# A change to a kernel

A Trainium2 kernel in raw Bass. Each change is traced through the code before it is run; then its result is given, and at the end why.

## The inputs

From the reference program:

~~~python
D_MODEL = 2048
BATCH = 1
SEQ = 256
DEPTH = 2
N_EVEN = (DEPTH + 1) // 2
N_ODD = DEPTH // 2
MIX_WIDTH = D_MODEL
A_HEAD_DIM = 128
A_WIDTH = D_MODEL // 2
A_HEADS = A_WIDTH // A_HEAD_DIM
MOBA_BLOCK = 256
MOBA_TOPK = 3
MOBA_Q_CHUNK = 32
B_WIDTH = MIX_WIDTH - A_WIDTH
B_CONV = 3
AB_IN = 3 * A_WIDTH + 3 * B_WIDTH
C_WIDTH = D_MODEL // 2
C_BLOCKS = 8
C_BLOCK_DIM = C_WIDTH // C_BLOCKS
C_CONV = 4
RG_C = 8.0
D_WIDTH = MIX_WIDTH - C_WIDTH
D_HEADS = 4
D_HEAD_DIM = D_WIDTH // D_HEADS
MLSTM_CHUNK = 64
CD_IN = 2 * C_WIDTH + 4 * D_WIDTH + 2 * D_HEADS
FFN_HIDDEN = -(-8 * D_MODEL // (3 * 256)) * 256
EPS = 1e-6
NEG_INF = -1e30
kernel_name = "hybrid_moba_conv_rglru_mlstm_adaln"
_drawn_inputs = setup_inputs
def setup_inputs(seed: int = 0) -> dict:
    key = jax.random.key(seed)
    ks = jax.random.split(key, 24)
    f32 = jnp.float32
    D = D_MODEL
    def nrm(k, shape, scale):
        return jax.random.normal(k, shape, f32) * scale
    i_b = nrm(ks[13], (N_ODD, D_HEADS), 0.1)
    f_b = jnp.linspace(3.0, 6.0, D_HEADS, dtype=f32)[None, :] + nrm(ks[14], (N_ODD, D_HEADS), 0.1)
    u = jax.random.uniform(ks[21], (N_ODD, C_WIDTH), f32, 0.9, 0.999)
    a0 = u ** (1.0 / RG_C)
    return {
        "x": nrm(ks[0], (BATCH, SEQ, D), 1.0),
        "c": nrm(ks[1], (BATCH, D), 1.0),
        "mod_w": nrm(ks[2], (DEPTH, D, 6 * D), 0.5 * D ** -0.5),
        "mod_b": nrm(ks[3], (DEPTH, 6 * D), 0.02),
        "norm_mix_g": 1.0 + nrm(ks[4], (DEPTH, D), 0.02),
        "norm_ffn_g": 1.0 + nrm(ks[5], (DEPTH, D), 0.02),
        "ffn_w1": nrm(ks[6], (DEPTH, D, FFN_HIDDEN), D ** -0.5),
        "ffn_w3": nrm(ks[7], (DEPTH, D, FFN_HIDDEN), D ** -0.5),
        "ffn_w2": nrm(ks[8], (DEPTH, FFN_HIDDEN, D), FFN_HIDDEN ** -0.5),
        "ab_w_in": nrm(ks[9], (N_EVEN, D, AB_IN), D ** -0.5),
        "ab_conv_w": nrm(ks[10], (N_EVEN, B_CONV, B_WIDTH), B_CONV ** -0.5),
        "ab_w_out": nrm(ks[11], (N_EVEN, MIX_WIDTH, D), MIX_WIDTH ** -0.5),
        "cd_w_in": nrm(ks[12], (N_ODD, D, CD_IN), D ** -0.5),
        "cd_gate_b": jnp.concatenate([i_b, f_b], axis=-1),
        "rg_conv_w": nrm(ks[15], (N_ODD, C_CONV, C_WIDTH), C_CONV ** -0.5),
        "rg_conv_b": nrm(ks[16], (N_ODD, C_WIDTH), 0.02),
        "rg_wa": nrm(ks[17], (N_ODD, C_BLOCKS, C_BLOCK_DIM, C_BLOCK_DIM), C_BLOCK_DIM ** -0.5),
        "rg_ba": nrm(ks[18], (N_ODD, C_WIDTH), 0.02),
        "rg_wx": nrm(ks[19], (N_ODD, C_BLOCKS, C_BLOCK_DIM, C_BLOCK_DIM), C_BLOCK_DIM ** -0.5),
        "rg_bx": nrm(ks[20], (N_ODD, C_WIDTH), 0.02),
        "rg_lambda": jnp.log(a0) - jnp.log1p(-a0),
        "cd_w_out": nrm(ks[22], (N_ODD, MIX_WIDTH, D), MIX_WIDTH ** -0.5),
        "final_norm_g": 1.0 + nrm(ks[23], (D,), 0.02),
    }
def setup_inputs(seed=0):
    import zlib
    import numpy as np
    out = dict(_drawn_inputs(seed))
    spreads = {}
    factors = {'rg_conv_b': 5.088, 'rg_ba': 64.0, 'rg_bx': 33.057, 'final_norm_g': 8.226}
    for name, (base, spread) in spreads.items():
        noise = np.random.default_rng([zlib.crc32(name.encode()), seed]).standard_normal(out[name].shape)
        drawn = base * np.exp(spread * noise) if base else spread * noise
        out[name] = __import__('jax').numpy.asarray(drawn.astype(out[name].dtype))
    for name, factor in factors.items():
        out[name] = (out[name] * factor).astype(out[name].dtype)
    return out
~~~

## The kernel

This version passes the check below. Parts that the changes do not touch are left out, as marked.

~~~python
from contextlib import ExitStack
import concourse.bass as bass
from concourse import mybir
F32 = mybir.dt.float32
F32R = mybir.dt.float32r
ALU = mybir.AluOpType
ACT = mybir.ActivationFunctionType
AX = mybir.AxisListType
P = 128
T = 256
D = 2048
KD = D // P
FFN = 5632
KF = FFN // P
# ... lines 15 to 17 left out
CHUNK_K = 2
GROUP = 4
RING = 4
MOD_GROUPS = 48
MOD_CHUNKS = KD // CHUNK_K
# ... lines 23 to 36 left out
class Gemm:
# ... lines 38 to 40 left out
        self.before = after if not drained else None
# ... lines 42 to 46 left out
    def parts(self):
# ... lines 48 to 51 left out
    def offset(self, half):
        return (half * self.n) % RING
    def quads(self, i, half):
        return self.quad0 + i * (self.n // 2) + (half * self.n - self.offset(half)) // RING
    def tiles(self, i, half):
        return self.tile0 + i * (2 * GROUP) + half * GROUP
    def groups(self, i, half):
        m = self.m(i)
        inside = half * (m // 2)
        if isinstance(i, int):
            return self.group0 + sum(self.mods[:i]) + inside
        lo = self.loop[0]
        return self.group0 + sum(self.mods[:lo]) + (i - lo) * m + inside
    def mod_chunk(self, i, half, j):
        m = self.m(i)
        if m == 1 and self.begins and isinstance(i, int) and i == 0:
            return (0, j) if half else None
        if m == 1 and j % 2 == 1:
            return 0, half * 4 + j // 2
        if m == 2 and j < MOD_CHUNKS:
            return 0, j
        if m == 4 and j < 8:
            return 0, j
        if m == 4 and 12 <= j < 20:
            return 1, j - 12
        return None
# ... lines 78 to 94 left out
        before = i - 1 if isinstance(i, int) else self.loop[0] - 1
        return (self, i - 1, 1), self.carries(before, 1)
def plan():
    ab = Gemm("store", KD, [1, 1, 1, 2, 2, 2], loop=(1, 3), fed=0)
    ab_out = Gemm("residual", KD, [2, 1], after=ab, fed=1)
    up0 = Gemm("swiglu", KD, [1] * 11, loop=(2, 11), after=ab_out, drained=True, fed=2)
    down0 = Gemm("residual", KF, [4, 2], after=up0)
    cd = Gemm("store", KD, [1] * 6, after=down0, drained=True, fed=3)
    cd_out = Gemm("residual", KD, [1, 1], after=cd, fed=4)
    up1 = Gemm("swiglu", KD, [1, 1, 1] + [0] * 8, loop=(4, 11), after=cd_out, drained=True, fed=5)
    down1 = Gemm("residual", KF, [0, 0], after=up1)
# ... lines 106 to 110 left out
def trunk(nc, x_t, weights, mod_weights, vectors, tables, distances, futures, gate_b, rg_w, out_t):
    ab, ab_out, up0, down0, cd, cd_out, up1, down1 = plan()
    gemms = (ab, ab_out, up0, down0, cd, cd_out, up1, down1)
    with ExitStack() as ctx:
        def sb(name, shape, dt=F32):
            return ctx.enter_context(nc.sbuf_tensor(name, shape, dt))
        def sem(name):
            return ctx.enter_context(nc.semaphore(name))
        raw = sb("raw", [P, RING, CHUNK_K, GROUP * P])
        high = sb("high", [P, RING, CHUNK_K, GROUP * P], F32R)
        low = sb("low", [P, RING, CHUNK_K, GROUP * P], F32R)
        mod_raw = sb("mod_raw", [P, RING, CHUNK_K, GROUP * P])
        mod_acc = sb("mod_acc", [P, CHUNK_K, GROUP * P])
        mod = sb("mod", [P, 4 * MOD_GROUPS])
        x = sb("x", [P, KD, T])
        acts = sb("acts", [P, KD, 2, T], F32R)
        cross = sb("cross", [P, GROUP, T])
        summed = sb("summed", [P, GROUP, T])
# ... lines 129 to 133 left out
        gates_w = sb("gates_w", [P, KD, 2, 8], F32R)
        small = sb("small", [P, 97])
# ... lines 136 to 139 left out
        bank = [ctx.enter_context(nc.psum_tensor(f"bank{b}", [P, 512], F32)) for b in range(8)]
        raw_landed = [sem(f"raw_landed{s}") for s in range(RING)]
        mod_landed = [sem(f"mod_landed{s}") for s in range(RING)]
# ... lines 143 to 146 left out
        futures_landed = sem("futures_landed")
        out_landed = sem("out_landed")
        high_ready = sem("high_ready")
        low_ready = sem("low_ready")
        low_ready_pool = sem("low_ready_pool")
# ... lines 152 to 154 left out
        tile_out = sem("tile_out")
# ... lines 156 to 163 left out
        mod_added = sem("mod_added")
        mod_folded = sem("mod_folded")
# ... lines 166 to 169 left out
        normed_ready = sem("normed_ready")
        feed_high = sem("feed_high")
# ... lines 172 to 190 left out
        gates_copied = sem("gates_copied")
        gates_summed = sem("gates_summed")
        gates_rows = sem("gates_rows")
        f_rows = sem("f_rows")
# ... lines 195 to 200 left out
        a_stored = sem("a_stored")
# ... lines 202 to 206 left out
        rg_sigmoid = sem("rg_sigmoid")
# ... lines 208 to 226 left out
        def t(name):
            a, b = TABLES[name]
            return tab[:, a:b]
        ident, ones, mean = t("ident"), t("ones")[:, 0:P], t("mean")
# ... lines 231 to 236 stand in the diff
        rms, inv_rms = mixer[:, 32], mixer[:, 33:34]
        x_view = x_t.rearrange("(j p) t -> p j t", p=P)
        out_view = out_t.rearrange("(j p) t -> p j t", p=P)
        def mod_part(layer, part):
            c = (layer * 6 + part) * KD
            return mod[:, c:c + KD]
        def shift_column(gm, k):
            n, layer, part = norms[gm]
            c = k // GROUP * 8 + GROUP + k % GROUP if n == 0 else (layer * 6 + part) * KD + k
            return mod[:, c:c + 1]
        def tiles(a, b):
            return mixer[:, a:b, :]
# ... lines 249 to 274 left out
        final_norm = 4
        def chunk_low(gm, i, half, j):
            jj = j + gm.offset(half)
            q = gm.quads(i, half) + jj // RING
            return low_ready_pool if jj % 2 else low_ready, q * (RING // 2) + jj % RING // 2 + 1
        RESIDUALS = {ab_out: 0, down0: 1, cd_out: 2, down1: 3}
        def residual_tile(gm, i, half, f):
            return RESIDUALS[gm] * KD + i * 8 + half * GROUP + f
        def prefilled(gm):
            return gm in norms and gm is not ab
        def is_drained(gm, i, half):
            return gm in RESIDUALS and (i, half) == (gm.bodies - 1, 1)
        def fed_by(gm, i, half):
# ... lines 288 to 293 stand in the diff
            return bank[4 * (1 - half) + n]
        def head_bank(h, n):
            half, first = ((1, 0), (0, 0), (0, 2), (1, 0))[h]
            return idle(half, first + n)
        block = ctx.enter_context(nc.Block())
        @block.sync
        def _(sp):
            def load_raw(gm, i, half, j):
                jj = j + gm.offset(half)
                g = gm.quads(i, half) * RING + jj
                s, count = chunk_low(gm, i, half, j)
                wait(sp, s, count - RING // 2)
                sp.dma_start(raw[:, jj % RING], weights[bass.ds(g, 1)].rearrange(
                    "g p (k n) -> p (g k) n", k=CHUNK_K)).then_inc(raw_landed[jj % RING], 16)
            def load_mod(group, j):
                g = group * MOD_CHUNKS + j
                wait(sp, mod_added, g - RING + 1)
                sp.dma_start(mod_raw[:, j % RING], mod_weights[bass.ds(g, 1)].rearrange(
                    "g p (k n) -> p (g k) n", k=CHUNK_K)).then_inc(mod_landed[j % RING], 16)
            sp.dma_start(vec[:], vectors).then_inc(vectors_landed, 16)
            for j in range(MOD_CHUNKS):
                load_mod(0, j)
            sp.dma_start(tab[:], tables).then_inc(tables_landed, 16)
            sp.dma_start(gate_flat[:, 0:384], distances).then_inc(tables_landed, 16)
            sp.dma_start(gbias[:], gate_b).then_inc(tables_landed, 16)
            sp.dma_start(x[:], x_view).then_inc(x_landed, 16)
            def first_half():
                for q in range(4):
                    if q:
                        for j in range(MOD_CHUNKS):
                            load_mod(2 * q, j)
                    for j in (2 * q, 2 * q + 1):
                        load_raw(ab, 0, 0, j)
                    for j in range(MOD_CHUNKS):
                        load_mod(2 * q + 1, j)
            def body(gm, i):
                for half in range(2):
                    if gm is ab and isinstance(i, int) and (i, half) == (0, 0):
# ... lines 332 to 346 stand in the diff
                        body(gm, part)
# ... lines 348 to 374 stand in the diff
                        body(gm, part)
                    else:
                        with pool.Fori(*part) as i:
                            body(gm, i)
        @block.scalar
        def _(act):
# ... lines 381 to 385 left out
            def split_high(gm, i, half, j):
                jj = j + gm.offset(half)
                q = gm.quads(i, half)
                act.wait_ge(raw_landed[jj % RING], q * 16 + 16 * (jj // RING + 1))
                wait(act, chunk_used, q * RING + jj - RING + 1)
                nc.scalar.activation(high[:, jj % RING], raw[:, jj % RING], ACT.Copy).then_inc(high_ready, 1)
            def copy_cross(gm, i, half, f):
                wait(act, tile_out, gm.tiles(i, half) + f - GROUP + 1)
                nc.scalar.copy(cross[:, f], bank[4 * half + f][:, T:2 * T]).then_inc(cross_copied, 1)
            def after_tile(gm, i, half, f):
                if gm.kind == "swiglu" and half == 0:
                    act.wait_ge(tile_out, gm.tiles(i, 0) + f + 1)
# ... lines 398 to 403 left out
                elif gm.kind == "residual":
                    n = residual_tile(gm, i, half, f)
                    act.wait_ge(x_updated, n + 1)
                    if n % KD < 2:
                        act.wait_ge(square_sum, n // KD + 1)
                    else:
                        act.wait_ge(squares_added, n // KD * (KD - 1) + n % KD - 1)
                    nc.scalar.activation(square[:, n % 2], x[:, n % KD], ACT.Square).then_inc(x_squared, 1)
            def first_half():
                for q in range(4):
                    for j in (2 * q, 2 * q + 1):
                        split_high(ab, 0, 0, j)
                    for j in (2 * q, 2 * q + 1):
                        feed(ab, j)
            def body(gm, i):
                for half in range(2):
                    before, _ = gm.previous(i, half)
# ... lines 421 to 424 left out
                    for j in range(gm.n):
# ... lines 426 to 431 left out
                        if before and 2 <= j < 2 + GROUP:
                            if j == 2:
                                act.wait_ge(chunk_used, gm.quads(i, half) * RING + gm.offset(half))
# ... lines 435 to 439 left out
                        if gm is cd_out and first and j == 5:
                            act.wait_ge(tile_out, cd_out.tile0)
# ... lines 442 to 458 left out
            def drain(gm, following=None):
# ... lines 460 to 464 left out
                for f in range(GROUP):
                    if f < GROUP - 1:
                        act.wait_ge(tile_multiplied, RESIDUALS[gm] * (GROUP - 1) + f + 1)
                    else:
                        act.wait_ge(chunk_used, (gm.quad0 + gm.bodies * gm.n // 2) * RING)
# ... lines 470 to 473 left out
            def root(n):
                act.wait_ge(square_sum, n + 1)
                nc.scalar.activation(rms, square_bank(n)[:, 0:T], ACT.Sqrt,
                                     bias=small[:, 95:96]).then_inc(rms_ready, 1)
            def feed(gm, j):
                if gm in norms:
                    for k in (2 * j, 2 * j + 1):
                        act.wait_ge(normed_ready, norms[gm][0] * KD + k + 1)
                        nc.scalar.activation(acts[:, k, 0], mixer[:, k], ACT.Identity,
                                             bias=shift_column(gm, k)).then_inc(feed_high, 1)
                else:
                    if j >= 4:
                        act.wait_ge(*((conv_ready, 1 if j < 6 else 2) if gm is ab_out
                                      else (mlstm_y_ready, 1 if j < 6 else 2)))
                    else:
                        act.wait_ge(*((heads_stored, 2 * j + 2) if gm is ab_out else (rg_y_ready, 1)))
                    nc.scalar.activation(acts[:, 2 * j:2 * j + 2, 0], y_pair(gm, j), ACT.Copy).then_inc(feed_high, 2)
            def copy_values(b, half, n):
                act.wait_ge(v_turned, b + 1)
                q = b % 4
                nc.scalar.copy(v_rows[:, q // 2, 512 * (q % 2):512 * (q % 2) + 512],
                               idle(half, n)[:]).then_inc(v_stored, 1)
# ... lines 496 to 500 left out
            def attention_step(n, half, j):
# ... lines 502 to 507 left out
                if 7 <= n <= 10 and j == 7:
                    for h in (2 * (n - 7), 2 * (n - 7) + 1):
                        act.wait_ge(probs_turned, h + 1)
                        wait(act, heads_out, h - 1)
                        nc.scalar.copy(probs_t(h), idle(half, h % 2)[:, 0:384]).then_inc(probs_stored, 1)
# ... lines 513 to 517 left out
                if 6 <= n <= 9 and j == 7:
                    for h in (2 * (n - 6), 2 * (n - 6) + 1):
                        act.wait_ge(scores_max, h + 1)
                        for q, (a, b) in enumerate(((0, 128), (128, 384))):
                            c = 2 * h + q
                            nc.scalar.activation(probs(h)[:, a:b], probs(h)[:, a:b], ACT.Exp, bias=small[:, c:c + 1],
                                                 accum_out=small[:, 16 + c:17 + c]).then_inc(probs_exp, 1)
                if 8 <= n <= 11 and j == 1:
                    for h in (2 * (n - 8), 2 * (n - 8) + 1):
                        act.wait_ge(heads_out, h + 1)
                        nc.scalar.copy(mixer[:, h], idle(1 - half, h % 2)[:, 0:T]).then_inc(heads_stored, 1)
            def rg_gates(gs, half):
                for g, b in gs:
                    act.wait_ge(rg_products, g + 1)
                    for q, (name, at) in enumerate((("rg_ba", 72), ("rg_bx", 80))):
                        nc.scalar.activation(mixer[:, at + g], idle(half, b)[:, q * T:q * T + T], ACT.Sigmoid,
                                             bias=v(name)[:, g:g + 1]).then_inc(rg_sigmoid, 1)
            def layer1_step(n, half, j):
                if (n, j) == (0, 6):
# ... lines 537 to 543 stand in the diff
                if (n, j) == (2, 3):
                    act.wait_ge(lam_exp1, 1)
                    nc.scalar.activation(small[:, 48:56], small[:, 40:48], ACT.Ln).then_inc(lam_log, 1)
                if (n, j) == (3, 0):
                    act.wait_ge(f_rows, 1)
# ... lines 549 to 552 left out
                    nc.scalar.activation(row(2), row(2), ACT.Ln).then_inc(f_log, 1)
                if (n, j) == (3, 6):
                    act.wait_ge(m_rows, 1)
                    nc.scalar.activation(row(3), row(2), ACT.Exp, scale=-1.0).then_inc(m_exp, 1)
                if (n, j) == (4, 7):
# ... lines 558 to 564 stand in the diff
                        act.wait_ge(w_minus, h + 1)
                        nc.scalar.activation(decay(h), decay(h), ACT.Exp, scale=-1.0).then_inc(w_exp, 1)
                if (n, j) == (7, 1):
                    act.wait_ge(log_a_ready, 1)
                    link(nc.scalar.activation(tiles(0, 8), tiles(72, 80), ACT.Exp))
                    nc.scalar.activation(tiles(72, 80), tiles(72, 80), ACT.Tanh, scale=-1.0).then_inc(a_ready, 1)
                if (n, j) == (8, 0):
                    act.wait_ge(u_square, 1)
                    nc.scalar.activation(tiles(64, 72), tiles(64, 72), ACT.Sqrt).then_inc(u_root, 1)
# ... lines 574 to 583 left out
                if (n, j) == (10, 6):
                    act.wait_ge(tile_out, cd.tiles(5, 0))
                    nc.scalar.activation(tiles(G_RG, G_RG + 8), tiles(G_RG, G_RG + 8),
                                         ACT.Gelu_apprx_tanh).then_inc(gelu_ready, 1)
                if (n, j) == (11, 6):
                    act.wait_ge(tile_out, cd.tiles(5, 1))
                    nc.scalar.activation(tiles(OG, OG + 4), tiles(OG, OG + 4), ACT.Sigmoid).then_inc(og_ready, 1)
# ... lines 591 to 600 left out
            drain(ab_out, up0)
            gemm(up0)
            gemm(down0)
            drain(down0, cd)
            gemm(cd)
            gemm(cd_out)
            drain(cd_out, up1)
            gemm(up1)
            gemm(down1)
            drain(down1)
            root(final_norm)
        @block.vector
        def _(dve):
# ... lines 614 to 618 left out
            def split_low(gm, i, half, j):
                jj = j + gm.offset(half)
                s = jj % RING
                if s % 2:
                    return
                dve.wait_ge(high_ready, gm.quads(i, half) * RING + jj + 1)
                nc.vector.tensor_tensor(low[:, s], raw[:, s], high[:, s].bitcast(F32),
                                        ALU.subtract).then_inc(low_ready, 1)
            def add_mod(group, j, acc=mod_acc):
                s = j % RING
# ... lines 629 to 635 stand in the diff
                        if k == 0:
                            dve.wait_ge(mod_added, group * MOD_CHUNKS + j)
                        ins = nc.vector.scalar_tensor_tensor(a, w, cs, a, ALU.mult, ALU.add)
                ins.then_inc(mod_added, 1)
            def store_mod(group, b):
                dve.wait_ge(mod_reduced, group + 1)
                nc.vector.tensor_tensor(mod[:, bass.ds(group * 4, 4)], b[:, 0:4],
                                        v("mod_b")[:, bass.ds(group * 4, 4)], ALU.add).then_inc(mod_ready, 1)
            def first_half():
                for q in range(5):
                    if q == 1:
                        inverse(0)
                    for j in range(2 * MOD_CHUNKS):
                        if q < 4:
                            group = 2 * q + j // MOD_CHUNKS
# ... lines 651 to 660 stand in the diff
                            dve.wait_ge(mod_ready, 2 * q)
                            scale, at = mod[:, 8 * q - 8:8 * q - 4], slice(4 * q - 4, 4 * q)
                            link(nc.vector.scalar_tensor_tensor(norm_gain[:, at], scale, 1.0, gain[:, 0, at],
                                                                ALU.add, ALU.mult))
                            for k in range(4 * q - 4, 4 * q):
                                normed(k)
                        if j in (3, 4):
                            for k in range(4 * q - 4 + 2 * (j - 3), 4 * q - 2 + 2 * (j - 3)):
                                low_part(ab, k)
            def tile_done(gm, i, half, f):
                tile = gm.tiles(i, half) + f
                dve.wait_ge(cross_copied, tile + 1)
                main = bank[4 * half + f][:, 0:T]
                if gm.kind == "store":
                    nc.vector.tensor_tensor(mixer[:, bass.ds(i * 8 + 4 * half + f, 1)],
                                            cross[:, f:f + 1], main.rearrange("p (a t) -> p a t", a=1),
                                            ALU.add).then_inc(tile_out, 1)
                elif gm.kind == "residual":
                    layer = 0 if gm in (ab_out, down0) else 1
                    gates = mod_part(layer, 2 if gm in (ab_out, cd_out) else 5)
                    nc.vector.tensor_tensor(summed[:, f], cross[:, f], main, ALU.add).then_inc(tile_out, 1)
                    dve.wait_ge(tile_out, tile + 1)
                    n = i * 8 + 4 * half + f
                    nc.vector.scalar_tensor_tensor(x[:, n], summed[:, f], gates[:, n:n + 1], x[:, n],
                                                   ALU.mult, ALU.add).then_inc(x_updated, 1)
                elif half == 0:
                    nc.vector.tensor_tensor(gate[:, f], cross[:, f], main, ALU.add).then_inc(tile_out, 1)
                else:
                    h0 = 0 if gm is up0 else KF
                    wait(dve, hidden_high, h0 + (i - 1) * GROUP + f + 1)
                    nc.vector.tensor_tensor(summed[:, f], cross[:, f], main, ALU.add).then_inc(tile_out, 1)
                    dve.wait_ge(tile_out, tile + 1)
# ... lines 693 to 695 left out
            def after_tile(gm, i, half, f):
                if gm.kind == "swiglu" and half == 1:
# ... lines 698 to 700 left out
                    nc.vector.tensor_tensor(hidden[:, bass.ds(n, 1), 1], summed[:, f:f + 1],
                                            hidden[:, bass.ds(n, 1), 0].bitcast(F32),
                                            ALU.subtract).then_inc(hidden_low, 1)
                if gm.kind == "residual":
# ... lines 705 to 710 left out
                    else:
                        dve.wait_ge(squares_added, n // KD * (KD - 1) + n % KD)
                        ins = nc.vector.tensor_tensor(square_acc, square_acc, square[:, n % 2], ALU.add)
                    ins.then_inc(squares_added, 1)
            def body(gm, i):
                for half in range(2):
                    groups = gm.groups(i, half)
# ... lines 718 to 722 left out
                    for j in range(gm.n):
# ... lines 724 to 738 left out
                        if m:
                            if m[1] == 0:
                                dve.wait_ge(mod_reduced, groups + m[0])
# ... lines 742 to 744 left out
                        if first and gm is ab_out and j == 5:
                            dve.wait_ge(tile_out, ab_out.tile0)
                            link(nc.vector.tensor_tensor(tiles(76, 80), tiles(76, 80), tiles(44, 48), ALU.mult))
                            nc.vector.tensor_copy(small[:, 94:95], small[:, 95:96]).then_inc(conv_ready, 1)
# ... lines 749 to 788 left out
            def low_part(gm, k):
                dve.wait_ge(feed_high, KD * gm.fed + k + 1)
                nc.vector.scalar_tensor_tensor(acts[:, k, 1], mixer[:, k], shift_column(gm, k),
                                               acts[:, k, 0].bitcast(F32), ALU.add,
                                               ALU.subtract).then_inc(feed_low, 1)
            def feed(gm, j):
# ... lines 795 to 799 left out
                else:
                    dve.wait_ge(feed_high, KD * gm.fed + 2 * j + 2)
                    nc.vector.tensor_tensor(acts[:, 2 * j:2 * j + 2, 1], y_pair(gm, j),
                                            acts[:, 2 * j:2 * j + 2, 0].bitcast(F32),
                                            ALU.subtract).then_inc(feed_low, 2)
# ... lines 805 to 838 left out
            def conv_step(n, j):
                if (n, j) == (8, 6):
                    dve.wait_ge(tile_out, ab.tiles(4, 0))
# ... lines 842 to 844 left out
                if (n, j) == (10, 6):
                    dve.wait_ge(tile_out, ab.tiles(4, 1))
                    nc.vector.tensor_tensor(tiles(72, 76), tiles(72, 76), tiles(32, 36), ALU.mult).then_inc(conv_ready, 1)
                if (n, j) == (11, 6):
                    dve.wait_ge(tile_out, ab.tiles(5, 1))
# ... lines 850 to 853 left out
            def rg_conv_tile(g):
                u, y = mixer[:, g], mixer[:, 64 + g]
                link(nc.vector.tensor_scalar(y, u, rtaps[:, g, 3:4], v("rg_conv_b")[:, g:g + 1], ALU.mult, ALU.add))
                for k in range(2, -1, -1):
                    s = 3 - k
                    ins = nc.vector.scalar_tensor_tensor(y[:, s:T], u[:, 0:T - s], rtaps[:, g, k:k + 1], y[:, s:T],
                                                         ALU.mult, ALU.add)
# ... lines 861 to 864 left out
            def gate_heads(q):
                dve.wait_ge(og_ready, q + 1)
                dve.wait_ge(head_done, 2 * q + 2)
                y = tiles(Q_D + 4 * q, Q_D + 4 * q + 4)
                nc.vector.tensor_tensor(y, y, tiles(OG + 4 * q, OG + 4 * q + 4), ALU.mult).then_inc(mlstm_y_ready, 1)
            def layer1_step(n, half, j):
                if (n, j) == (0, 7):
# ... lines 872 to 882 stand in the diff
                if (n, j) == (2, 4):
                    link(nc.vector.tensor_scalar(small[:, 32:40], v("rg_lambda"), -1.0, 0.0, ALU.mult, ALU.max))
                    dve.wait_ge(lam_log, 1)
                    link(nc.vector.tensor_tensor(small[:, 32:40], small[:, 32:40], small[:, 48:56], ALU.add))
                    link(nc.vector.tensor_scalar(small[:, 32:40], small[:, 32:40], -8.0, None, ALU.mult))
                if (n, j) == (2, 7):
                    dve.wait_ge(gates_rows, 1)
                    link(nc.vector.tensor_scalar(row(0), idle(half, 0)[0:4, 0:T], gbias[0:4, 0:1], None, ALU.add))
                    nc.vector.tensor_scalar(row(1), idle(half, 0)[0:4, T:2 * T], gbias[0:4, 1:2], None,
                                            ALU.add).then_inc(f_rows, 1)
                if (n, j) == (3, 1):
                    dve.wait_ge(f_exp, 1)
                    nc.vector.tensor_scalar(row(2), row(2), 1.0, None, ALU.add).then_inc(f_exp1, 1)
                if (n, j) == (3, 3):
                    dve.wait_ge(f_log, 1)
                    link(nc.vector.scalar_tensor_tensor(row(1), row(1), 0.0, row(2), ALU.min, ALU.subtract))
                    link(nc.vector.tensor_tensor_scan(row(3), t("ones")[0:4], row(1), 0.0, ALU.mult, ALU.add))
                    link(nc.vector.tensor_tensor(row(0), row(0), row(3), ALU.subtract))
                    link(nc.vector.tensor_tensor_scan(row(1), row(0), row(0), 0.0, ALU.max, ALU.max))
                    nc.vector.tensor_tensor(row(2), row(3), row(1), ALU.add).then_inc(m_rows, 1)
                if n == 2 and j >= 6:
                    dve.wait_ge(tile_out, cd.tiles(1, 0))
# ... lines 905 to 909 left out
                if (n, j) == (5, 1):
                    dve.wait_ge(a_turned, 1)
                    nc.vector.tensor_copy(small[:, 80:88], idle(1 - half, 3)[:, 0:8]).then_inc(a_stored, 1)
                if (n, j) == (6, 4):
                    dve.wait_ge(rg_sigmoid, 16)
# ... lines 915 to 919 left out
                if n in (6, 7) and j == 7:
                    pair = (2 * (n - 6), 2 * (n - 6) + 1)
                    dve.wait_ge(futures_landed, 16)
                    dve.wait_ge(a_stored, 1)
# ... lines 924 to 968 left out
            drain(ab_out, up0)
            gemm(up0)
            gemm(down0)
            drain(down0, cd)
            gemm(cd)
            gemm(cd_out)
            drain(cd_out, up1)
            gemm(up1)
            gemm(down1)
            drain(down1)
            inverse(final_norm)
            for k in range(KD):
                nc.vector.scalar_tensor_tensor(mixer[:, k], x[:, k], gain[:, final_norm, k:k + 1], inv_rms[:, 0],
                                               ALU.mult, ALU.mult).then_inc(normalised, 1)
# ... lines 983 to 998 stand in the diff
                kt, s, b = CHUNK_K * j + k, (j + gm.offset(half)) % RING, bank[4 * half + f]
                wl, wh = low[:, s, k, f * P:f * P + P], high[:, s, k, f * P:f * P + P]
                last = kt == CHUNK_K * gm.n - 1
                if last:
# ... lines 1003 to 1020 left out
            def first_half():
                for q in range(4):
                    for group in (2 * q, 2 * q + 1):
                        wait(pe, mod_ready, group - 1)
                        sum_mod(group, bank[6 + group % 2], (cross, summed)[group % 2])
                    for j in (2 * q, 2 * q + 1):
                        pe.wait_ge(*chunk_low(ab, 0, 0, j))
                        for k in range(CHUNK_K):
                            pe.wait_ge(feed_low, CHUNK_K * j + k + 1)
                            for f in range(GROUP):
                                ins = multiply(ab, 0, j, k, f)
                        ins.then_inc(chunk_used, 1)
            def body(gm, i):
                for half in range(2):
                    groups = gm.groups(i, half)
# ... lines 1036 to 1045 left out
                    for j in range(gm.n):
# ... lines 1047 to 1049 left out
                        else:
                            pe.wait_ge(*chunk_low(gm, i, half, j))
                            if first and gm.fed is None:
                                pe.wait_ge(hidden_low, (0 if gm is down0 else KF) + 2 * j + 2)
                            for k in range(CHUNK_K):
                                if first and gm.fed is not None:
                                    pe.wait_ge(feed_low, KD * gm.fed + CHUNK_K * j + k + 1)
                                for f in range(GROUP):
                                    if j == 0 and k == 0:
                                        wait(pe, tile_out, gm.tiles(i, half) + f - 2 * GROUP + 1)
                                        if f == GROUP - 1:
                                            pe.wait_ge(mod_ready, groups)
                                    ins = multiply(gm, half, j, k, f)
                            ins.then_inc(chunk_used, 1)
                        if gm in (ab, cd) and isinstance(i, int):
                            if j == 3:
                                wait(pe, tile_out, gm.tiles(i, half))
                            mixer_step(gm, 2 * i + half, half, j)
                        r = gm.reduced_after(i, half, j)
                        if r is not None:
                            pe.wait_ge(tile_out, gm.tiles(i, half))
                            sum_mod(groups + r, idle(half, 3))
            def gemm(gm):
                for part in gm.parts():
                    if isinstance(part, int):
                        body(gm, part)
# ... lines 1076 to 1087 stand in the diff
                    ins = pe.transpose(dst[:, q * P:q * P + P], src, ident)
                ins.then_inc(v_turned, 1)
            def banks_back(gm, n):
                if gm is ab:
                    if n == 7:
                        pe.wait_ge(v_stored, 4)
                    if 7 <= n <= 10:
                        pe.wait_ge(scores_max, 2 * (n - 6))
# ... lines 1096 to 1102 stand in the diff
            def mixer_step(gm, n, half, j):
                if gm is ab:
                    attention_step(n, half, j)
                else:
# ... lines 1107 to 1144 left out
            def head_products(h):
                w, c0 = weighted(h), head_bank(h, 0)
                pe.matmul(c0[:, 0:T], ones, w[:, 0:256], start=True, stop=False)
                pe.matmul(c0[:, P:T], ones, w[:, 256:384], start=False, stop=True)
                pe.matmul(c0[:, T:2 * T], select[0:4, h], row(3), start=True, stop=True)
                for e in range(TILES_D):
                    c = (2 * h + e) * P
                    o = head_bank(h, 1)[:, e * T:e * T + T]
                    pe.matmul(o, v_rows[:, 0, c:c + P], w[:, 0:256], start=True, stop=False)
                    ins = pe.matmul(o[:, P:T], v_rows[:, 1, c:c + P], w[:, 256:384], start=False, stop=True)
                ins.then_inc(num_ready, 1)
# ... lines 1156 to 1176 stand in the diff
                    rg_gate_products(((0, 0), (1, 1), (2, 2)), half)
                if (n, j) == (4, 5):
                    pe.wait_ge(m_rows, 1)
                    for s in range(2):
                        ins = pe.matmul(idle(half, 3)[:, 4 * s:4 * s + 4], row(0)[:, s * P:s * P + P],
                                        ident[0:4, 0:4], start=True, stop=True)
# ... lines 1183 to 1185 left out
                if (n, j) == (5, 6):
                    pe.wait_ge(rg_sigmoid, 10)
                    rg_gate_products(((6, 0), (7, 1)), half)
                if n in (6, 7) and j == 3:
                    pair = (2 * (n - 6), 2 * (n - 6) + 1)
                    pe.wait_ge(futures_landed, 16)
# ... lines 1192 to 1240 left out
def kernel(**inputs):
# ... lines 1242 to 1250 left out
        return np.stack([_chunks(w1), _chunks(w3)], axis=1).reshape(-1, 128, 1024)
# ... lines 1252 to 1272 left out
    ], axis=1)
    gate_b = np.ascontiguousarray(a["cd_gate_b"].reshape(2, 4).T)
    rg_w = np.stack([a["rg_wa"][0], a["rg_wx"][0]]).transpose(2, 0, 1, 3).reshape(128, 2048)
    n = np.arange(128)
    back = n[:, None] - n[None, :]
    causal = np.where(back >= 0, -back, -1e34).astype(np.float32)
    distance = np.concatenate([causal, -(back + 128).astype(np.float32), causal], axis=1)
    later = np.where(n[:, None] > n[None, :], 1e30, 0.0).astype(np.float32)
    future = np.concatenate([later, np.zeros((128, 128), np.float32), later], axis=1)
    select = np.zeros((128, 4, 128), np.float32)
    for h in range(4):
# ... lines 1284 to 1290 stand in the diff
    nc = bacc.Bacc("TRN2", target_bir_lowering=False, num_devices=1, dynamic_dma_scratch_size=1024)
    args = [nc.dram_tensor(k, w.shape, F32, kind="ExternalInput").ap() for k, w in arrays.items()]
    out = nc.dram_tensor("out_t", (D, T), F32, kind="ExternalOutput").ap()
    trunk(nc, *args, out)
    r = run_bass_kernel_spmd(nc, [arrays], core_ids=[0])
    return np.ascontiguousarray(r.results[0]["out_t"].T)[None]
~~~

## The check

Each version is built for the chip and then run in the instruction-level simulator with its race detector on. The run must end, and the outputs must be finite and agree with the reference within bounds. A version can fail by a data race, a semaphore race, a deadlock, NaN or inf, wrong values, a read of memory that it has not written, or a refusal by the build. The simulator fills memory that was never written with NaN and refuses most reads of bytes that still belong to an earlier tile. The race detector takes semaphore waits and drains, with what follows from them, as order. Queue order serves between TensorE's matmuls and transposes, except in the row-tile case below; on another engine it does not order a compute instruction's write after an earlier compute instruction's read, whatever the distance. It also counts as data races, when nothing orders them, two engines on one PSUM bank and 32-partition quadrant, reads included; two matmuls from different row tiles of one tiling mode into one bank and quadrant; and two Pool instructions in which different Q7 cores both read or both write the same 16 partitions, the cores being counted from each operand's start partition. A wait on an engine's compute instruction covers its earlier compute instructions. Most reads of SBUF or PSUM bytes last written under another tensor's name are refused, padding included.

## Change 1, to the kernel above

~~~diff
--- before.py
+++ after.py
@@ -231,6 +231,8 @@
         gate_flat = gate[:].rearrange("p a t -> p (a t)")
         distance, future = gate_flat[:, 0:384], gate_flat[:, 0:384]
         select = gate_flat[0:4, 384:896].rearrange("p (h m) -> p h m", h=HEADS_D)
+        pick = gate_flat[0:16, 896:904]
+        gate_cross, gate_sums = summed[0:16, 2], summed[0:16, 3]
         square, square_acc = gate[:, 0:2], gate[:, 2]
         gain = v("gain").rearrange("p (n j) -> p n j", j=KD)
         w_gates = v("w_gates").rearrange("p (k n) -> p k n", n=8)
@@ -288,6 +290,8 @@
             if gm in (ab, cd) and isinstance(i, int) and (i, half) == (gm.bodies - 1, 1):
                 return ab_out if gm is ab else cd_out
             return None
+        def accumulator(acc, k):
+            return acc[:, k] if acc is mod_acc else acc[:, k * 2:k * 2 + 2].rearrange("p a t -> p (a t)")
         def square_bank(n):
             return bank[5] if n == 0 else bank[0]
         def idle(half, n):
@@ -332,15 +336,15 @@
                         first_half()
                         continue
                     for j in range(gm.n):
+                        m = gm.mod_chunk(i, half, j)
+                        if m:
+                            load_mod(gm.groups(i, half) + m[0], m[1])
                         load_raw(gm, i, half, j)
                         if gm is cd and (i, half, j) == (0, 0, 3):
                             sp.wait_ge(tile_out, gm.tile0)
                             sp.wait_ge(square_sum, 3)
                             sp.dma_start(flat(56, 64), rg_w).then_inc(rg_landed, 16)
-                            sp.dma_start(gate_flat[:, 0:896], futures).then_inc(futures_landed, 16)
-                        m = gm.mod_chunk(i, half, j)
-                        if m:
-                            load_mod(gm.groups(i, half) + m[0], m[1])
+                            sp.dma_start(gate_flat[:, 0:904], futures).then_inc(futures_landed, 16)
             for gm in gemms:
                 for part in gm.parts():
                     if isinstance(part, int):
@@ -348,27 +352,40 @@
                     else:
                         with sp.Fori(*part) as i:
                             body(gm, i)
-            parts = ((0, 4), (4, 8), (8, 12), (12, 14), (14, 16))
+            parts = ((0, 2), (2, 6), (6, 10), (10, 14), (14, 16))
             for a, b in parts:
                 sp.wait_ge(normalised, b)
                 sp.dma_start(out_view[:, a:b], tiles(a, b)).then_inc(out_landed, 16)
             sp.wait_ge(out_landed, 16 * len(parts))
         @block.gpsimd
         def _(pool):
+            def split(gm, i, half, j):
+                jj = j + gm.offset(half)
+                s = jj % RING
+                pool.wait_ge(high_ready, gm.quads(i, half) * RING + jj + 1)
+                nc.gpsimd.tensor_tensor(low[:, s], raw[:, s], high[:, s].bitcast(F32),
+                                        ALU.subtract).then_inc(low_ready_pool, 1)
+            def fold(group, acc=mod_acc):
+                pool.wait_ge(mod_added, (group + 1) * MOD_CHUNKS)
+                a = accumulator(acc, 0)
+                nc.gpsimd.tensor_tensor(a, a, accumulator(acc, 1), ALU.add).then_inc(mod_folded, 1)
+            def first_half():
+                for q in range(4):
+                    fold(2 * q, cross)
+                    split(ab, 0, 0, 2 * q + 1)
+                    fold(2 * q + 1, summed)
             def body(gm, i):
                 for half in range(2):
+                    if gm is ab and isinstance(i, int) and (i, half) == (0, 0):
+                        first_half()
+                        continue
                     for j in range(gm.n):
                         jj = j + gm.offset(half)
                         if jj % 2:
-                            pool.wait_ge(high_ready, gm.quads(i, half) * RING + jj + 1)
-                            s = jj % RING
-                            nc.gpsimd.tensor_tensor(low[:, s], raw[:, s], high[:, s].bitcast(F32),
-                                                    ALU.subtract).then_inc(low_ready_pool, 1)
+                            split(gm, i, half, j)
                         m = gm.mod_chunk(i, half, j)
                         if m and m[1] == MOD_CHUNKS - 1:
-                            pool.wait_ge(mod_added, (gm.groups(i, half) + m[0] + 1) * MOD_CHUNKS)
-                            nc.gpsimd.tensor_tensor(mod_acc[:, 0], mod_acc[:, 0], mod_acc[:, 1],
-                                                    ALU.add).then_inc(mod_folded, 1)
+                            fold(gm.groups(i, half) + m[0])
             for gm in gemms:
                 for part in gm.parts():
                     if isinstance(part, int):
@@ -537,7 +554,7 @@
                     nc.scalar.activation(gates_w[:, :, 0], w_gates, ACT.Copy).then_inc(gates_high, 1)
                 if (n, j) == (1, 7):
                     act.wait_ge(gates_done, 1)
-                    nc.scalar.copy(small[:, 0:32], idle(half, 0)[:, 0:32]).then_inc(gates_copied, 1)
+                    nc.scalar.copy(gate_cross, idle(half, 0)[0:16, T:2 * T]).then_inc(gates_copied, 1)
                 if (n, j) == (2, 1):
                     link(nc.scalar.activation(small[:, 40:48], v("rg_lambda"), ACT.Abs))
                     nc.scalar.activation(small[:, 40:48], small[:, 40:48], ACT.Exp, scale=-1.0).then_inc(lam_exp, 1)
@@ -558,7 +575,7 @@
                     rg_gates(((0, 0), (1, 1), (2, 2)), half)
                 if (n, j) == (5, 7):
                     rg_gates(((3, 0), (4, 1), (5, 2)), half)
-                if (n, j) == (6, 2):
+                if (n, j) == (6, 0):
                     rg_gates(((6, 0), (7, 1)), 1 - half)
                 if n in (6, 7) and j == 7:
                     for h in (2 * (n - 6), 2 * (n - 6) + 1):
@@ -629,7 +646,7 @@
                 dve.wait_ge(mod_landed[s], group * 32 + 16 * (j // RING + 1))
                 for k in range(CHUNK_K):
                     w, cs = mod_raw[:, s, k], cond[:, 2 * j + k:2 * j + k + 1]
-                    a = acc[:, k] if acc is mod_acc else acc[:, k * 2:k * 2 + 2].rearrange("p a t -> p (a t)")
+                    a = accumulator(acc, k)
                     if j == 0:
                         ins = nc.vector.tensor_scalar(a, w, cs, None, ALU.mult)
                     else:
@@ -651,10 +668,10 @@
                             if j % MOD_CHUNKS == 0:
                                 wait(dve, mod_reduced, group - 1)
                             add_mod(group, j % MOD_CHUNKS, (cross, summed)[group % 2])
+                            if j == 12:
+                                split_low(ab, 0, 0, 2 * q)
                         if q == 0:
                             continue
-                        if j == 0:
-                            split_low(ab, 0, 0, 2 * q - 2)
                         if j == 1:
                             for group in (2 * q - 2, 2 * q - 1):
                                 store_mod(group, bank[6 + group % 2])
@@ -872,11 +889,10 @@
                     dve.wait_ge(gates_high, 1)
                     nc.vector.tensor_tensor(gates_w[:, :, 1], w_gates, gates_w[:, :, 0].bitcast(F32),
                                             ALU.subtract).then_inc(gates_split, 1)
-                if (n, j) == (2, 0):
+                if (n, j) == (1, 7):
                     dve.wait_ge(gates_copied, 1)
-                    g4 = small[:, 0:32].rearrange("p (s b n) -> p s b n", s=2, b=2)
-                    nc.vector.tensor_tensor(small[:, 64:80].rearrange("p (s n) -> p s n", s=2), g4[:, :, 0],
-                                            g4[:, :, 1], ALU.add).then_inc(gates_summed, 1)
+                    nc.vector.tensor_tensor(gate_sums, gate_cross, idle(half, 0)[0:16, 0:T],
+                                            ALU.add).then_inc(gates_summed, 1)
                 if (n, j) == (2, 2):
                     dve.wait_ge(lam_exp, 1)
                     nc.vector.tensor_scalar(small[:, 40:48], small[:, 40:48], 1.0, None, ALU.add).then_inc(lam_exp1, 1)
@@ -983,16 +999,10 @@
         @block.tensor
         def _(pe):
             def sum_mod(group, b, acc=mod_acc):
-                if acc is mod_acc:
-                    pe.wait_ge(mod_folded, group - 7)
-                    parts = [acc[:, 0]]
-                else:
-                    pe.wait_ge(mod_added, (group + 1) * MOD_CHUNKS)
-                    parts = [acc[:, k * 2:k * 2 + 2].rearrange("p a t -> p (a t)") for k in range(CHUNK_K)]
+                pe.wait_ge(mod_folded, group + 1)
+                a = accumulator(acc, 0)
                 for f in range(4):
-                    for n, a in enumerate(parts):
-                        ins = pe.matmul(b[:, f:f + 1], a[:, f * P:f * P + P], ones[:, 0:1],
-                                        start=(n == 0), stop=(n == len(parts) - 1))
+                    ins = pe.matmul(b[:, f:f + 1], a[:, f * P:f * P + P], ones[:, 0:1], start=True, stop=True)
                 ins.then_inc(mod_reduced, 1)
             def multiply(gm, half, j, k, f):
                 operand = hidden if gm in (down0, down1) else acts
@@ -1076,12 +1086,20 @@
                     else:
                         with pe.Fori(*part) as i:
                             body(gm, i)
+            def keep_warm(n, times):
+                pe.wait_ge(tile_out, (ab_out, down0, cd_out, down1)[n - 1].tiles(1, 1))
+                for _ in range(times):
+                    pe.matmul(bank[1][:], acts[:, 0, 0, 0:P], acts[:, 0].rearrange("p a t -> p (a t)"),
+                              start=True, stop=True)
             def norm(n):
+                keep_warm(n, 6)
                 pe.wait_ge(squares_added, n * (KD - 1))
                 pe.matmul(square_bank(n)[:, 0:T], mean, square_acc, start=True, stop=False)
                 pe.wait_ge(x_squared, 4 + n * KD)
                 pe.matmul(square_bank(n)[:, 0:T], mean, square[:, (KD - 1) % 2], start=False,
                           stop=True).then_inc(square_sum, 1)
+                if n != final_norm:
+                    keep_warm(n, 12)
             def turn_values(first_tile, b, dst):
                 for q in range(4):
                     src = mixer[:, first_tile + 4 * (b % 2) + q, P * (b // 2):P * (b // 2) + P]
@@ -1096,7 +1114,7 @@
                     if 8 <= n <= 11:
                         pe.wait_ge(heads_stored, 2 * (n - 7))
                     return
-                for s, count in {2: [(gates_copied, 1)], 3: [(f_rows, 1)], 5: [(rg_sigmoid, 6), (a_stored, 1)],
+                for s, count in {2: [(gates_summed, 1)], 3: [(f_rows, 1)], 5: [(rg_sigmoid, 6), (a_stored, 1)],
                                  6: [(rg_sigmoid, 16)], 7: [(p_ready, 2)], 8: [(p_ready, 4)], 9: [(v_stored, 8)],
                                  10: [(head_done, 1)], 11: [(head_done, 3)]}.get(n, ()):
                     pe.wait_ge(s, count)
@@ -1156,21 +1174,17 @@
             def layer1_step(n, half, j):
                 if (n, j) == (1, 3):
                     pe.wait_ge(gates_split, 1)
-                    for s in range(2):
-                        for k in range(KD):
-                            gp = idle(half, 0)[:, 16 * s:16 * s + 16]
-                            pe.matmul(gp, acts[:, k, 0, s * P:s * P + P],
-                                      gates_w[:, k].rearrange("p a n -> p (a n)"), start=(k == 0), stop=False)
-                            ins = pe.matmul(gp[:, 0:8], acts[:, k, 1, s * P:s * P + P], gates_w[:, k, 0],
-                                            start=False, stop=(k == KD - 1))
+                    for k in range(KD):
+                        ins = pe.matmul(idle(half, 0)[0:16], gates_w[:, k].rearrange("p a n -> p (a n)"),
+                                        acts[:, k].rearrange("p a t -> p (a t)"), start=(k == 0),
+                                        stop=(k == KD - 1))
                     ins.then_inc(gates_done, 1)
                 if (n, j) == (2, 3):
                     pe.wait_ge(gates_summed, 1)
+                    pe.wait_ge(futures_landed, 16)
                     for q in range(2):
-                        for s in range(2):
-                            ins = pe.matmul(idle(half, 0)[0:4, q * T + s * P:q * T + s * P + P],
-                                            small[:, 64 + 8 * s + 4 * q:68 + 8 * s + 4 * q], ident,
-                                            start=True, stop=True)
+                        ins = pe.matmul(idle(half, 0)[0:4, q * T:q * T + T], pick[:, 4 * q:4 * q + 4], gate_sums,
+                                        start=True, stop=True)
                     ins.then_inc(gates_rows, 1)
                 if (n, j) == (4, 3):
                     pe.wait_ge(rg_landed, 16)
@@ -1284,7 +1298,9 @@
         select[h, h] = 1.0
     tables = np.concatenate([np.eye(128, dtype=np.float32), np.ones((128, 256), np.float32),
                              np.full((128, 128), 1 / D, np.float32)], axis=1)
-    futures = np.concatenate([future, select.reshape(128, 512)], axis=1)
+    pick = np.zeros((128, 8), np.float32)
+    pick[n[:16], n[:16] % 8] = 1.0
+    futures = np.concatenate([future, select.reshape(128, 512), pick], axis=1)
     arrays = {"x_t": a["x"][0].T, "weights": weights, "mod_weights": mod_weights, "vectors": vectors,
               "tables": tables, "distances": distance, "futures": futures, "gate_b": gate_b, "rg_w": rg_w}
     arrays = {k: np.ascontiguousarray(w) for k, w in arrays.items()}
~~~

### Trace

1. The hunks in order:
   - New views `pick` (gate columns 896:904), `gate_cross` and `gate_sums` (rows 0:16 of summed 2 and 3).
   - New helper `accumulator`.
   - SP: `load_mod` now precedes `load_raw`; the futures DMA grows to 904 columns; the output parts are recut.
   - Pool: new `split`, `fold` and a `first_half`.
   - ACT: the (1,7) copy reads the cross columns; the last rg gates move from (6,2) to (6,0).
   - DVE: `split_low` moves to j==12 of its own q; the gate sum moves to (1,7).
   - PE: `sum_mod` takes one folded part; `keep_warm` goes on both sides of `norm`; `banks_back` waits on gates_summed; gate products are 16x512; rows come through `pick`.
   - Host: `pick` is appended to futures.

2. Load order. Could SP block on mod_added before a raw chunk that DVE needs? `load_mod` waits for mod_added >= g-3, so chunk g-4 must be added. That chunk belongs to an earlier position, for example j-4 with m=2 or eight positions back with m=1. DVE reaches it using raw chunks already issued, so there is no cycle. The wait also protects the mod_raw slot, g % 4.

3. Width of the futures DMA. gate has 4*256 = 1024 columns, so 904 fits. The host array is 384+512+8 = 904 wide. The view `pick[:, 4q:4q+4]` is written before PE reads it, since (2,3) now has `pe.wait_ge(futures_landed, 16)`. The DMA itself waits for square_sum 3. Whether a hidden view uses columns 896:904 cannot be seen.

4. Output parts: 2+4+4+4+2 = 16 tiles, with waits at normalised 2, 6, 10, 14, 16. Each wait equals its slice end, and the final count is 80.

5. Fold in the first half. Group 0 is in cross and group 1 in summed. Pool waits for mod_added 8(g+1), adds part 1 into part 0 in place, and increments mod_folded to g+1. PE waits for g+1. DVE restarts the same buffer for group 2 after `wait(dve, mod_reduced, 1)`, which means group 0 was summed after its fold. Groups 6 and 7 follow the same pattern. Later groups in mod_acc get g+1 because the first eight are now counted; the old group-7 becomes group+1. All agree.

6. Deadlock in the first half? At q=0 DVE reaches j=12 and waits for high_ready 1. ACT can split chunk 0 because SP issued its load before group 1's mods. At q=1 ACT must first finish feed(0) and feed(1), which need normed tiles 0 to 3. DVE produces those in the early j steps of q=1, before j=12. At q=2 chunk 4 needs chunk_used 1. PE gets there with low 0 and feed_low 2, both done in q=1. Chunk 5's load needs Pool's split of chunk 1, which lies between fold(0) and fold(1). At q=3 chunk 6 follows the same pattern. Pool splits 1, 3, 5, 7 and DVE 0, 2, 4, 6. Nothing circular.

7. Gate arithmetic. The stationary operand is gates_w[:,k] as [128,16]: columns 0:8 high, 8:16 low. The moving operand is acts[:,k] as [128,512]: high tokens, then low. The output [16,512] fills one bank, 2 KiB. Adding column halves leaves weight-high rows 0:8 and weight-low rows 8:16. `pick[n, n % 8]` adds rows r and r+8. For q=0 columns 0:4 give i gates, for q=1 columns 4:8 give f gates, each [4,256]. The extra low-by-low term only refines. Values hold.

8. Gate ordering. ACT reads the right half of bank 0 after gates_done, and DVE reads the left half only after gates_copied, so the two do not collide on the bank. DVE has one PSUM input. PE's n=2 work waits for gates_summed. At cd the tile kind is "store", which leaves summed free in the printed tile code. The placement of `row` and `decay` is left out, so no finding rests on it.

9. rg gates at (6,0). The products of (5,6) sit in idle(1,0) and idle(1,1), banks 0 and 1; `1 - half` at n=6 is 1, so the same banks. PE waits for rg_sigmoid 16 before half 6 reuses them. This closes.

10. `keep_warm`, PSUM side. It writes bank[1] after tile_out reaches residual.tiles(1,1), that is tile0+12. All tiles of half (1,0), in banks 0 to 3, are then evacuated. The square bank is 0 for n >= 1, and the draining half uses 4 to 7. Later writes to bank 1 are PE's own, with start=True. No conflict in PSUM.

11. `keep_warm`, SBUF side. It reads `acts[:, 0, 0, 0:P]` and all of `acts[:, 0]`. Who writes these next? ACT's `feed` for the next gemm writes `acts[:, k, 0]` with k=0, and DVE's `low_part` writes `acts[:, 0, 1]`. The first call, six matmuls, precedes the `square_sum` increment. ACT's `root` waits on square_sum n+1, and rms, normed_ready and feed follow. Those reads are covered.

12. The second call, `if n != final_norm: keep_warm(n, 12)`, follows the increment. Take n=2, between down0 and cd. PE increments square_sum to 3, then issues 12 matmuls with no increment. ACT passes `wait_ge(square_sum, 3)`, takes the root, DVE inverts and makes normed tile 0, and ACT's feed waits only for `normed_ready, norms[gm][0] * KD + 1`. It then overwrites acts[:,0,0]. Does any wait there cover the 12 reads? The next chunk_used comes from cd's chunk 0, which itself needs feed_low for k=0 and 1, so feed(0) cannot depend on it.

13. Could mod_ready supply the order through a later sum_mod? cd's scale is part 1 of layer 1, groups 28 to 31. Mods through down0 sum to 8+9+3+11+6 = 37 groups, so those are reduced well before norm(2). For up1, groups 40 to 43 lie under the 45 reduced by then. No such edge is needed or printed. The same gap stands at norm(1), though group 19 is near its limit there and the hidden lines might add an edge. DVE's low_part waits only for feed_high, so its write to acts[:,0,1] is unordered too.

14. Weighing. The reads in the second `keep_warm` and the feed writes touch the same bytes on different engines with no semaphore between them. The Trainium skill's architecture page says the engines run in parallel and are ordered only through semaphores. The missing edge is structural, whatever the timing. The rest closed on printed lines, apart from hidden aliases. The forecast is a data race on acts[:,0], first possible after norm(1) and clear at norm(2). The remaining doubt is a hidden wait in front of feed.

Verdict before the run: it fails with a data race (chance of passing: 14 in 100).

### Result

The version failed with a data race.

~~~text
RaceCondition: Single-core race (core 0)
WRITE(acts) without proper synchronization with prior op READ(acts) which is PE instruction #2236, but this WRITE is only synchronized with PE instructions through #2224.
Prior Instruction I-12321 :  PE Matmult out=[dt.float32@bank1_set:[[512, 128], [1, 512]]] in=[dt.float32r@acts_set:[[8192, 128], [1, 512]], dt.float32r@acts_set:[[8192, 128], [1, 128]]] start_tensor_calc=True stop_tensor_calc=True tile_size=(128, 128) tile_position=(0, 0) 
Current Instruction I-3743 : ACT Activation wait:S[normed_ready]>=17 out=[dt.float32r@acts_set:[[8192, 128], [1, 256]]] in=[dt.float32@mixer_set:[[22528, 128], [1, 256]], dt.float32@mod_set+48:[[192, 128], [1, 1]], 1, 0] func=ActivationFunctionType.Identity  update:S[feed_high]++1
~~~

## Trying a fix

Step 12 found this fault. The message shows it at norm(1): the ACT write waits for normed_ready 17, which covers PE only through #2224; #2236 is twelve instructions later, matching `keep_warm(n, 12)`. A completion count from its last matmul must precede `feed`; this keeps the overlap with root and normalisation.

~~~diff
--- before.py
+++ after.py
@@ -169,4 +169,5 @@
         square_sum = sem("square_sum")
         normed_ready = sem("normed_ready")
+        warmed = sem("warmed")
         feed_high = sem("feed_high")
         feed_low = sem("feed_low")
@@ -496,4 +497,5 @@
                 if gm in norms:
                     for k in (2 * j, 2 * j + 1):
+                        wait(act, warmed, norms[gm][0])
                         act.wait_ge(normed_ready, norms[gm][0] * KD + k + 1)
                         nc.scalar.activation(acts[:, k, 0], mixer[:, k], ACT.Identity,
@@ -1090,6 +1092,7 @@
                 pe.wait_ge(tile_out, (ab_out, down0, cd_out, down1)[n - 1].tiles(1, 1))
                 for _ in range(times):
-                    pe.matmul(bank[1][:], acts[:, 0, 0, 0:P], acts[:, 0].rearrange("p a t -> p (a t)"),
-                              start=True, stop=True)
+                    ins = pe.matmul(bank[1][:], acts[:, 0, 0, 0:P], acts[:, 0].rearrange("p a t -> p (a t)"),
+                                    start=True, stop=True)
+                return ins
             def norm(n):
                 keep_warm(n, 6)
@@ -1100,5 +1103,5 @@
                           stop=True).then_inc(square_sum, 1)
                 if n != final_norm:
-                    keep_warm(n, 12)
+                    keep_warm(n, 12).then_inc(warmed, 1)
             def turn_values(first_tile, b, dst):
                 for q in range(4):
~~~

Norms 1, 2 and 3 raise warmed to 1, 2 and 3, and the feeds of up0, cd and up1 wait for those counts. DVE's low write follows through feed_high. The twelve matmuls need only a tile_out count already reached, so no cycle appears. The new risks are one more semaphore, the left-out `wait` helper at count zero for ab, and a second fault in the gate rows, whose aliases are left out. These weigh little. Chance of passing: 86 in 100.

The patched version passed the check.

The run confirms that ordering the last warm matmul before `feed` closes the race; it was not run on a chip. The patch cures the fault and gives up the overlap of those matmuls with the first feed. "A completion count from its last matmul must precede `feed`" is too strong: a count on a later PE matmul, issued before PE waits for that feed, would cover the reads too, and warm matmuls whose operands nothing rewrites in that span would need no count. That `norms` gives 1, 2 and 3 and that `wait` takes zero rested on left-out lines.

## Why change 1 failed

A write must be synchronized with an earlier read on another engine, as the message says; the Trainium skill's architecture page agrees that engines are ordered only through semaphores. Before the change `norm` issued nothing after its increment of `square_sum`, so that count covered the earlier PE reads of `acts`.

On a chip the overlap is real, but the product goes to bank 1. No printed line uses it, and the patched version leaves junk there too. ACT's write is not altered by a reader. Only the checker objects, provided the next real product in bank 1 starts with start=True; the full body of `multiply` is left out.

The trace in hindsight. The forecast was right. Step 12 decided it. It walked through n = 2; the run met the same gap at n = 1, which steps 13 and 14 had allowed.

Step 6 is false where it says "low 0 and feed_low 2, both done in q=1". `split_low(ab, 0, 0, 2 * q)` at j == 12 handles chunk 0 in q = 0; only feed_low 2 belongs to q = 1. The absence of a cycle still stands.

Steps 3, 8 and 13 leaned on left-out lines. The failing run settles the doubt about a hidden edge at `norm(1)`: none covered the last warm read. The patched version, which keeps the other edits, settles the aliasing doubts of steps 3 and 8 for the simulator only.

To carry over. When filler matmuls are added after the instruction that carries a semaphore increment, list every operand they read and find its next writer: the increment does not cover them, even if their result is thrown away.
